# A change to a kernel

A Trainium2 kernel in raw Bass. Each change is traced through the code before it is run; then its result is given, and at the end why.

## The inputs

From the reference program:

~~~python
D_MODEL = 1024
BATCH = 1
SEQ = 256
DEPTH = 2
DEC_BATCH = 8
DEC_SEQ = 16
PAST_LEN = 512
CHUNK = 64
N_A = max(1, DEPTH // 2)
N_B = DEPTH - N_A
EPS = 1e-6
D_FF = 2816
PLE_DIM = 256
SSM_EXPAND = 2
D_INNER = SSM_EXPAND * D_MODEL
SSM_HEAD_DIM = 64
SSM_HEADS = D_INNER // SSM_HEAD_DIM
SSM_GROUPS = 4
SSM_HPG = SSM_HEADS // SSM_GROUPS
D_STATE = 128
CONV_W = 4
GN = SSM_GROUPS * D_STATE
CONV_DIM = D_INNER + 2 * GN
IN_A = D_INNER + CONV_DIM + SSM_HEADS
SSD_CHUNK = CHUNK
MLA_HEADS = 16
Q_LORA = 512
KV_LORA = 256
QK_NOPE = 64
QK_ROPE = 32
V_HEAD = 64
ROPE_BASE = 10000.0
ATTN_SCALE = (QK_NOPE + QK_ROPE) ** -0.5
Q_BLOCK = 128
kernel_name = 'yoco_ssd_mla_macaron_stream_step'
~~~

The reference program's inputs, by name, type and shape:

~~~text
x_prompt: float32 [1, 256, 1024]
x_sample: float32 [8, 16, 1024]
p_prompt: float32 [2, 1, 256, 256]
p_sample: float32 [2, 8, 16, 256]
state_conv: float32 [1, 8, 3, 3072]
state_ssm: float32 [1, 8, 32, 64, 128]
cache_kv_latent: float32 [8, 512, 256]
cache_k_rope: float32 [8, 512, 32]
ln_ffn1: float32 [2, 1024]
w1_gate: float32 [2, 1024, 2816]
w1_up: float32 [2, 1024, 2816]
w1_down: float32 [2, 2816, 1024]
ln_mix: float32 [2, 1024]
ln_ffn2: float32 [2, 1024]
w2_gate: float32 [2, 1024, 2816]
w2_up: float32 [2, 1024, 2816]
w2_down: float32 [2, 2816, 1024]
ln_ple: float32 [2, 1024]
w_ple_in: float32 [2, 256, 1024]
w_ple_gate: float32 [2, 1024, 1024]
a_in_proj: float32 [1, 1024, 5152]
a_conv_w: float32 [1, 4, 3072]
a_conv_b: float32 [1, 3072]
a_dt_bias: float32 [1, 32]
a_A_log: float32 [1, 32]
a_D: float32 [1, 32]
a_norm: float32 [1, 2048]
a_out_proj: float32 [1, 2048, 1024]
ln_kv: float32 [1024]
w_kv_a: float32 [1024, 288]
kv_norm: float32 [256]
kr_norm: float32 [32]
w_kv_b: float32 [256, 2048]
k_norm: float32 [64]
b_w_dq: float32 [1, 1024, 512]
b_q_norm: float32 [1, 512]
b_w_q_b: float32 [1, 512, 1536]
b_qn_nope: float32 [1, 64]
b_qn_rope: float32 [1, 32]
b_w_o: float32 [1, 1024, 1024]
~~~

## The kernel

This version passes the check below. Parts that the changes do not touch are left out, as marked.

~~~python
import concourse.bass as bass
from concourse import mybir
from contextlib import ExitStack
import numpy as np
F32 = mybir.dt.float32
F32R = mybir.dt.float32r
ALU = mybir.AluOpType
ACT = mybir.ActivationFunctionType
AX = mybir.AxisListType
P = 128
D_MODEL = 1024
SEQ, STREAMS, STEPS = 256, 8, 16
TOK = SEQ + STREAMS * STEPS
TT = TOK // P
KD = D_MODEL // P
# ... lines 16 to 24 left out
PAST = 512
KEYS = PAST + STEPS
MH, NOPE, ROPE, VH = 16, 64, 32, 64
QD = NOPE + ROPE
Q_LORA, KV_LORA = 512, 256
SCALE = (NOPE + ROPE) ** -0.5
# ... lines 31 to 37 left out
BASE, WIDTH = {}, []
# ... lines 39 to 57 left out
def build(nc, T):
    ctx = ExitStack()
    with ctx:
        def sb(name, shape, dt=F32, c=ctx):
            return c.enter_context(nc.sbuf_tensor(name, shape, dt))
        def sem(name):
            return ctx.enter_context(nc.semaphore(name))
        h = sb("h", [P, KD, TOK])
        xh = sb("xh", [P, KD, TOK], F32R)
        xl = sb("xl", [P, KD, TOK], F32R)
# ... lines 68 to 121 left out
            S = sb("S", [P, STREAMS, 512], F32, ssd)
# ... lines 123 to 134 left out
        with ExitStack() as mla:
# ... lines 136 to 138 left out
            Qs = sb("Qs", [P, STREAMS, MH, STEPS], F32, mla)
            with ExitStack() as split:
                wk = sb("wk", [P, 2, MH * NOPE], F32, split)
            wkl = sb("wkl", [P, 2, MH * NOPE], F32R, mla)
            wkh = sb("wkh", [P, 2, MH * NOPE], F32R, mla)
# ... lines 144 to 147 left out
            cTh = sb("cTh", [P, 2, 2, KEYS], F32R, mla)
# ... lines 149 to 151 left out
            krow = sb("krow", [P, TT, QD], F32, mla)
# ... lines 153 to 155 left out
            with ExitStack() as split:
                cTb = sb("cTb", [P, 2, 2, KEYS], F32, split)
            cTl = sb("cTl", [P, 2, 2, KEYS], F32R, mla)
            sq5 = sb("sq5", [P, 2, 512], F32, mla)
            rsn = sb("rsn", [P, MH], F32, mla)
            kn = sb("kn", [P, 2, 8 * QD], F32, mla)
            Pb = sb("Pb", [P, 2, 640], F32, mla)
            gq = sb("gq", [P, 3], F32, mla)
            sm = sb("sm", [P, 96], F32, mla)
# ... lines 165 to 182 left out
        rsT = std
        rsT2 = sqt
# ... lines 185 to 188 left out
        qgr = Pb[:, 0, 0:Q_LORA]
# ... lines 190 to 192 left out
        kraw = sq5[:, :, :].rearrange("p a c -> p (a c)")[0:3 * ROPE, 0:KEYS]
        def q_stack(b):
            return (xh if b < STREAMS // 2 else xl)[:, 2 * (b % 4):2 * (b % 4) + 2, SEQ:TOK]
        def k_stack(b):
            return wkh[0:3 * ROPE, b % 2, 0:KEYS]
# ... lines 198 to 204 left out
        filled = sem("filled")
# ... lines 206 to 295 left out
        rs_ev = sem("rs_ev")
        rs_st = sem("rs_st")
        rk_ld = [sem(f"rk_ld{i}") for i in range(2)]
        s_added = sem("s_added")
        cq_ready = sem("cq_ready")
        cq_std = sem("cq_std")
        cqn_ready = sem("cqn_ready")
        cq_turn_ps = sem("cq_turn_ps")
        cq_hi = sem("cq_hi")
        cq_lo = sem("cq_lo")
        q_sq = sem("q_sq")
        q_sum = sem("q_sum")
        q_std = sem("q_std")
        gq_ready = sem("gq_ready")
        qb_evac = sem("qb_evac")
        q_rows_ready = sem("q_rows_ready")
        q_turn_ps = sem("q_turn_ps")
        q_kept = sem("q_kept")
        w_ld = sem("w_ld")
        ex_ps = sem("ex_ps")
        key_sq = sem("key_sq")
        key_sum = sem("key_sum")
        key_std = sem("key_std")
        key_rows_ready = sem("key_rows_ready")
        key_turn_ps = sem("key_turn_ps")
        key_kept = sem("key_kept")
        vp_ps = sem("vp_ps")
        vp_ev = sem("vp_ev")
# ... lines 324 to 329 stand in the diff
        pt_ev = sem("pt_ev")
        po_ps = sem("po_ps")
        oh_ready = sem("oh_ready")
        ol_ready = sem("ol_ready")
        c_ld = [sem(f"c_ld{i}") for i in range(2)]
        rope_ld = sem("rope_ld")
        cn_ld = [sem(f"cn_ld{i}") for i in range(2)]
        sc_ps = sem("sc_ps")
        s_max_ready = sem("s_max_ready")
        s_exp_ready = sem("s_exp_ready")
        s_out_kept = sem("s_out_kept")
        s_head_ps = sem("s_head_ps")
        out_st = sem("out_st")
        mask_ld = sem("mask_ld")
        block = ctx.enter_context(nc.Block())
        MIX, PI, PG, KV, DQ, QB, WO = (BASE[x] for x in ("mix", "pi0", "pg0", "kv", "dq", "qb", "wo"))
        PIN_BANK, PG_BANK = (4, 5, 6, 0, 1, 2, 3, 4), (5, 6, 0, 1)
        KV_BANK = (2, 3, 5)
        ITEMS = 6
        EX_BANK = (0, 1, 4, 5)
        UNITS = 2 * STREAMS
        CRED = SLOTS
        IN_BANK = (6, 7, 1, 2, 6, 7, 6, 7, 6, 7)
        def in_block(g, b):
            return MIX + 1 + MIX_ORDER.index(("in", g, b))
        def out_block(g, b):
            return MIX + 1 + MIX_ORDER.index(("out", g, b))
        def f_bank(g, j):
# ... lines 358 to 364 left out
        def y_hi(g, k):
            return yh[:, k, :] if g < GROUPS - 1 else xh[:, 4 + k, :]
        def y_lo(g, k):
            return yl[:, k, :] if g < GROUPS - 1 else xl[:, 4 + k, :]
# ... lines 369 to 376 left out
        rs_rows = nc.dram_tensor("rs_rows", (STREAMS, MH, KEYS), F32, kind="Internal").ap()
        kr_rows = nc.dram_tensor("kr_rows", (ROPE, STREAMS * STEPS), F32, kind="Internal").ap()
        def rs_past(b0, b1, at, n):
            return bass.AP(rs_rows.tensor, b0 * MH * KEYS + at, [[KEYS, MH * (b1 - b0)], [1, n]])
        def rs_spread(u):
            return bass.AP(rs_rows.tensor, u * (MH // 2) * KEYS, [[KEYS, MH // 2], [0, STEPS], [1, KEYS]])
# ... lines 383 to 403 left out
        def _(pool):
            c = [KD]
            def step(ins):
                c[0] += 1
                ins.then_inc(sq_step, 1)
                pool.wait_ge(sq_step, c[0])
# ... lines 410 to 419 left out
            pool.memset(ones[:, :], 1.0).then_inc(filled, 1)
            pool.memset(xp[:, :, :], 0.0).then_inc(filled, 1)
# ... lines 422 to 429 left out
            pool.memset(Cm[:, :, :], 0.0).then_inc(filled, 1)
# ... lines 431 to 463 left out
            pool.memset(krow[:, :, :], 0.0).then_inc(filled, 1)
# ... lines 465 to 468 left out
            pool.dma_start(T["kr"], krow[:, :, NOPE:QD]).then_inc(out_st, 16)
# ... lines 470 to 475 left out
            pool.dma_start(wv[:], T["wv"]).then_inc(w_ld, 16)
            pool.wait_ge(gq_ready, 2)
            for e in range(4 * TT):
                t, H2, x, qr = e % TT, ROPE // 2, q_rope(e), q_rows(e)[:, :, NOPE:QD]
                xs_ = q_sin
                pool.wait_ge(qb_evac, e + 1)
                if e:
                    pool.wait_ge(q_rows_ready, e)
                pool.tensor_tensor(xs_, x, bc(sinr[:, t, :], (P, 4, ROPE), 1), ALU.mult)
                step(pool.tensor_tensor(qr, x, bc(cosr[:, t, :], (P, 4, ROPE), 1), ALU.mult))
                pool.tensor_tensor(qr[:, :, 0:H2], qr[:, :, 0:H2], xs_[:, :, H2:ROPE], ALU.subtract)
                pool.tensor_tensor(qr[:, :, H2:ROPE], qr[:, :, H2:ROPE], xs_[:, :, 0:H2], ALU.add).then_inc(q_rows_ready, 1)
            pool.wait_ge(out_st, 16 * 3)
            pool.wait_ge(cT_ready, 1)
            pool.dma_start(mk, T["mk"]).then_inc(mask_ld, 16)
            pool.dma_start(kr_rows, krT[NOPE:QD, SEQ:TOK]).then_inc(rope_ld, 16)
            pool.memset(Pb[:, :, KEYS:640], 0.0).then_inc(filled, 1)
            for b in range(STREAMS):
                if b >= 2:
                    pool.wait_ge(past_ps, 8 * (b - 1))
                pool.dma_start(cTb[:, b % 2, :, 0:PAST], T["cacheT"][b]).then_inc(c_ld[b % 2], 16)
                if b == 2:
                    pool.wait_ge(rs_ev, 1)
                    pool.dma_start(bass.AP(rs_rows.tensor, PAST, [[KEYS, MH], [MH * KEYS, STREAMS], [1, STEPS]]),
                                   rsT2[0:MH, P:2 * P]).then_inc(rs_st, 16)
                elif b == 3:
                    pool.wait_ge(stack_hi, 2)
# ... lines 503 to 511 stand in the diff
            def past_keys(b):
                if b < 2:
                    pool.wait_ge(past_ps, 8 * (STREAMS - 1 + b))
                    pool.dma_start(cTb[:, b, :, 0:PAST], T["cacheT"][b]).then_inc(c_ld[b], 16)
                else:
                    pool.wait_ge(qc_ps, 8)
                    pool.wait_ge(past_lo, STREAMS + b)
                    pool.dma_start(craw, T["cacheT"][b]).then_inc(c_ld[b % 2], 16)
            def past_rope(b):
                if b:
                    pool.wait_ge(stack_lo, 2 + b)
                else:
                    pool.wait_ge(rope_ld, 80)
                pool.dma_start(kraw[:, 0:PAST], T["krcT"][b]).then_inc(rope_ld, 16)
                pool.dma_start(kraw[:, PAST:KEYS], kr_spread(b)).then_inc(rope_ld, 16)
            def past_values(b):
                pool.wait_ge(po_ps, MH + 2 * max(b - 1, 0))
                pool.dma_start(cnat[:, b % 2], T["cache"][b]).then_inc(cn_ld[b % 2], 16)
                pool.dma_start(vnew[0:STEPS, b % 2, :], ckv[STEPS * b:STEPS * b + STEPS, 2, :]).then_inc(cn_ld[b % 2], 16)
            def past_rstd_rows(u):
                if u >= 2:
                    pool.wait_ge(s_added, u - 1)
# ... lines 534 to 539 stand in the diff
            past_rstd_rows(0)
            past_rstd_rows(1)
            pool.wait_ge(p_masked, MH)
            pool.memset(vnew, 0.0).then_inc(filled, 1)
            pool.wait_ge(filled, 6)
            past_values(0)
            past_values(1)
            pool.wait_ge(rs_ev, 3)
# ... lines 548 to 562 stand in the diff
            squares(6)
            pool.dma_start(praw, T["p"][1]).then_inc(p_ld, 16)
            squares(7)
            for k in range(KD):
                pool.wait_ge(h_new, 8 * NORMS + k + 1)
                pool.dma_start(T["y"][:, k, :], h[:, k, :]).then_inc(out_st, 16)
            pool.wait_ge(out_st, 16 * (3 + KD))
        @block.scalar
        def _(act):
            A = nc.scalar.activation
            c = [0]
            def step(ins):
                c[0] += 1
                ins.then_inc(act_chain, 1)
                act.wait_ge(act_chain, c[0])
            def hi_split(n, i=0):
                if n >= NBLK:
                    return
                r = n % SLOTS
                act.wait_ge(raw_loaded[r], i * 16 + 16 * (n // SLOTS + 1))
                act.wait_ge(blk, i * SLOTS + (n + 1))
                w = WIDTH[n]
                A(whi[:, r, 0:w], raw[:, r, 0:w], ACT.Copy).then_inc(hi_ready, 1)
            def norm_std(m):
                act.preload_act_table(ACT.Sqrt)
                act.wait_ge(ms_ready, m + (m < 5))
                A(std[:, :], bank[NORM_BANK[m]][:, 0:TOK], ACT.Sqrt, bias=EPS, scale=1.0 / D_MODEL).then_inc(std_ready, 1)
            def x_hi(m, k):
                act.wait_ge(h_new, 8 * m + k + 1)
                A(xh[:, k, :], h[:, k, :], ACT.Copy, scale=gains[:, m, k:k + 1]).then_inc(xh_ready, 1)
            def gate_up(u, m=None):
                base = BASE[f"gu{u}"]
                def pair(i, n0, last=False):
                    for j in range(2):
# ... lines 597 to 603 left out
                        A(ah[:, i * 2 + (n0 // 2 + j), :], tu[:, j, :], ACT.Copy).then_inc(ah_ready, 1)
# ... lines 605 to 611 left out
            def down(u, m):
                for j in range(KD):
                    if u % 2 and j == KD - 2:
                        act.wait_ge(p_ld, 16 * (4 + u // 2))
                        A(phi[:, :, :], praw, ACT.Copy).then_inc(ph_ready, 1)
# ... lines 617 to 619 left out
            def kx_hi(k):
                act.wait_ge(h_new, 32 + k + 1)
                A(kxh[:, k, :], h[:, k, :], ACT.Copy, scale=gains[:, NORMS, k:k + 1]).then_inc(kxh_ready, 1)
            def ple_act(l, m):
                for i in range(2):
# ... lines 625 to 629 left out
                    for jj in range(4):
                        A(pin[:, 4 * i + jj, :], bank[PIN_BANK[4 * i + jj]][:, 0:TOK], ACT.Copy).then_inc(pin_ready, 1)
# ... lines 632 to 638 left out
            for r in range(AHEAD):
                act.wait_ge(raw_loaded[r], 16)
                A(whi[:, r, 0:WIDTH[r]], raw[:, r, 0:WIDTH[r]], ACT.Copy).then_inc(hi_ready, 1)
# ... lines 642 to 660 left out
            def in_proj(g, b):
# ... lines 662 to 664 left out
                if b < 6:
                    ch = channels(g, b)
                    step(A(samp(xp[:, s, :])[:, :, 0:3], cstate[:, ch, :].rearrange("p (s t) -> p s t", t=3), ACT.Copy))
                    act.wait_ge(in_evac, 10 * g + b + 1)
                    A(cy[:, s, 0:CW], xp[:, s, 0:CW], ACT.Identity, bias=cw[:, ch, CONV_W:CONV_W + 1],
                      scale=cw[:, ch, 0:1]).then_inc(c0_ready, 1)
                    A(cout[:, ch, 0:3], xp[:, s, SEQ:SEQ + 3], ACT.Copy)
                    A(cout[:, ch, 3:27].rearrange("p (s t) -> p s t", t=3), samp(xp[:, s, :])[:, :, STEPS:STEPS + 3],
                      ACT.Copy).then_inc(cout_ready, 1)
# ... lines 674 to 677 left out
            def dt_exps():
# ... lines 679 to 681 left out
                A(dv[3], dv[2], ACT.Exp, scale=-1.0).then_inc(dt_act, 1)
                act.wait_ge(dt_dve, 2)
                A(dv[5], dv[4], ACT.Ln).then_inc(dt_act, 1)
            def decay_exps():
                act.wait_ge(ac_ps, 1)
                A(acsT[:, :], bank[4][0:HEADS, 0:TOK], ACT.Copy)
# ... lines 688 to 692 left out
            def seg_diff(g, t):
                act.wait_ge(seg_ld[t], 16 * (g + 1))
                for hh in range(HPG):
                    v = seg[:, t, tiles(hh)]
                    ins = A(v, v, ACT.Relu, bias=acs[:, t, HPG * g + hh:HPG * g + hh + 1], scale=-1.0)
                step(ins)
            def seg_exps(g):
                for t in range(TT):
                    A(seg[:, t, :], seg[:, t, :], ACT.Exp, scale=-1.0).then_inc(decay_ready, 1)
# ... lines 702 to 704 left out
            def y_split(g, i):
                act.wait_ge(y_ready, 4 * g + i + 1)
                A(y_hi(g, i), zs[:, i, :], ACT.Copy, scale=ang[:, 4 * g + i:4 * g + i + 1]).then_inc(yh_ready, 1)
# ... lines 708 to 760 left out
            A(std[:, :], bank[4][:, 0:TOK], ACT.Sqrt, bias=EPS, scale=1.0 / D_INNER).then_inc(y_std, 1)
# ... lines 762 to 780 left out
            def token_std(m, x):
                act.wait_ge(rt_ps, x + 1)
                A(rows[:, x, :], bank[4][:, 0:TT], ACT.Sqrt, bias=EPS, scale=1.0 / D_MODEL).then_inc(row_std, 1)
# ... lines 784 to 788 left out
            for t in range(TT):
# ... lines 790 to 792 left out
                A(rsc[:, t, 2:3], rsc[:, t, 0:1], ACT.Sqrt, bias=EPS, scale=1.0 / KV_LORA)
                A(rsc[:, t, 3:4], rsc[:, t, 1:2], ACT.Sqrt, bias=EPS, scale=1.0 / ROPE).then_inc(kv_std, 1)
            gate_up(2)
            act.wait_ge(cT_ps, 1)
            for k in range(2):
                A(cT[:, k, :], bank[5 + k][:, 0:TOK], ACT.Copy)
            A(krT[0:QD, :], bank[4][0:QD, 0:TOK], ACT.Copy).then_inc(cT_ready, 1)
# ... lines 800 to 803 left out
            for t in range(TT):
                act.wait_ge(cq_ready, t + 1)
                step(A(sq5[:, 0, :], cqr[:, t, :], ACT.Square, accum_out=rsc[:, t, 0:1]))
                A(rsc[:, t, 2:3], rsc[:, t, 0:1], ACT.Sqrt, bias=EPS, scale=1.0 / Q_LORA).then_inc(cq_std, 1)
            act.wait_ge(cq_turn_ps, 1)
            for k in range(4):
                A(xh[:, k, :], bank[4 + k][:, 0:TOK], ACT.Copy).then_inc(cq_hi, 1)
# ... lines 811 to 816 left out
            def q_evac(e):
                cg, t = divmod(e, TT)
                act.wait_ge(q_turn_ps, e + 1)
                src = bank[6 + e % 2][0:QD, :].rearrange("p (h t) -> p h t", h=4)
                if t < 2:
                    A(Qp[0:QD, 4 * cg:4 * cg + 4, tiles(t)], src, ACT.Copy, scale=gq[0:QD, 2:3]).then_inc(q_kept, 1)
                else:
                    A(Qs[0:QD, :, 4 * cg:4 * cg + 4, :],
                      bank[6 + e % 2][0:QD, :].rearrange("p (h b q) -> p b h q", h=4, q=STEPS),
                      ACT.Copy, scale=gq[0:QD, 2:3]).then_inc(q_kept, 1)
            act.wait_ge(gq_ready, 1)
            for cg in range(4):
# ... lines 829 to 831 left out
                for t in range(TT):
# ... lines 833 to 839 left out
                    A(sm[:, o + 8:o + 12], sm[:, o:o + 4], ACT.Sqrt, bias=EPS, scale=1.0 / NOPE)
                    A(sm[:, o + 12:o + 16], sm[:, o + 4:o + 8], ACT.Sqrt, bias=EPS, scale=1.0 / ROPE).then_inc(q_std, 1)
# ... lines 842 to 853 left out
            def key_evac(w):
                t, g = divmod(w, 2)
                act.wait_ge(key_turn_ps, w + 1)
                for x in range(2):
                    last = A(Kp[0:QD, 8 * g + 4 * x:8 * g + 4 * x + 4, tiles(t)],
                             bank[2 + x][0:QD, :].rearrange("p (h t) -> p h t", h=4), ACT.Copy)
                last.then_inc(key_kept, 1)
            key_square(0)
            for w in range(ITEMS):
# ... lines 863 to 866 left out
                A(sm[:, o + 8:o + 16], sm[:, o:o + 8], ACT.Sqrt, bias=EPS, scale=1.0 / NOPE).then_inc(key_std, 1)
# ... lines 868 to 870 left out
            for k in range(2):
                A(wkh[:, k, :], wk[:, k, :], ACT.Copy).then_inc(wk_hi, 1)
            for v in range(4):
                act.wait_ge(vp_ps, v + 1)
                A(Vp[:, v // 2, 512 * (v % 2):512 * (v % 2) + 512], bank[4 + v][:, :], ACT.Copy).then_inc(vp_ev, 1)
            def past_split(b):
                act.wait_ge(c_ld[b % 2], 16 * (b // 2 + 1))
                A(cTh[:, b % 2, :, 0:PAST], cTb[:, b % 2, :, 0:PAST], ACT.Copy).then_inc(past_hi, 1)
# ... lines 879 to 885 left out
            def p_exp(x):
                s, o = x % 2, 48 + 8 * (x % 2)
                act.wait_ge(p_max_ready, x + 1)
                A(Pb[:, s, 0:128], Pb[:, s, 0:128], ACT.Exp, bias=sm[:, o + 2:o + 3], scale=SCALE, accum_out=sm[:, o + 4:o + 5])
                A(Pb[:, s, 128:384], Pb[:, s, 128:384], ACT.Exp, bias=sm[:, o + 3:o + 4], scale=SCALE,
                  accum_out=sm[:, o + 5:o + 6]).then_inc(p_exp_ready, 1)
# ... lines 892 to 894 left out
            for x in range(MH):
# ... lines 896 to 899 left out
                if x == 1:
                    act.wait_ge(rs_turn_ps, 1)
                    A(rsT2[0:MH, P:2 * P], bank[2][0:MH, 0:P], ACT.Copy).then_inc(rs_ev, 1)
                act.wait_ge(pt_ps, x + 1)
                A(PT[:, 0:384], bank[6][:, 0:384], ACT.Copy).then_inc(pt_ev, 1)
                if x in (2, 4):
                    y = (xh, xl)[x // 4]
                    act.wait_ge(q_kept, 12)
                    A(y[NOPE:QD, :, SEQ:TOK], Qs[NOPE:QD, 2 * x - 4:2 * x, :, :].rearrange("p b h q -> p (b h q)").rearrange(
                        "p (k c) -> p k c", k=KD), ACT.Copy).then_inc(stack_hi, 1)
                if x == MH - 2:
                    act.wait_ge(past_sum, 48)
                    A(ksq[:, :, 0:6], ksq[:, :, 0:6], ACT.Sqrt, bias=EPS, scale=1.0 / NOPE).then_inc(past_std, 1)
                if x == MH - 1:
                    act.wait_ge(rs_turn_ps, 2)
                    A(rsT[0:6 * MH, :], bank[2][0:6 * MH, 0:3 * P], ACT.Copy)
                    A(rsT2[0:6 * MH, 0:P], bank[2][0:6 * MH, 3 * P:4 * P], ACT.Copy).then_inc(rs_ev, 1)
# ... lines 917 to 920 left out
                if x % 2:
                    act.wait_ge(po_ps, x + 1)
                    A(xh[:, x // 2, 0:SEQ], bank[7 if x // 2 % 2 else 3][:, 0:SEQ], ACT.Copy).then_inc(oh_ready, 1)
            def keys_split(b):
                s = b % 2
                act.wait_ge(c_ld[s], 16 * (STREAMS // 2 + b // 2 + 1))
                if b >= 2:
                    act.wait_ge(sc_ps, 2 * b - 2)
                A(cTh[:, s, :, 0:PAST], craw if b >= 2 else cTb[:, s, :, 0:PAST], ACT.Copy)
                A(cTh[:, s, :, PAST:KEYS], cT[:, :, SEQ + STEPS * b:SEQ + STEPS * b + STEPS], ACT.Copy).then_inc(past_hi, 1)
                act.wait_ge(rope_ld, 80 + 32 * (b + 1))
                A(k_stack(b), kraw, ACT.Copy).then_inc(stack_hi, 1)
            act.wait_ge(past_sum, 8 * STREAMS)
            A(ksq[:, :, 6:8], ksq[:, :, 6:8], ACT.Sqrt, bias=EPS, scale=1.0 / NOPE).then_inc(past_std, 1)
            keys_split(0)
            for j in range(8):
                act.wait_ge(qc_ps, j + 1)
                for k in range(2):
                    ins = A(QCh[:, k, :, 2 * j:2 * j + 2, :],
                            bank[j % 4][:, tiles(k, 2 * P)].rearrange("p (h b q) -> p b h q", h=2, b=STREAMS), ACT.Copy)
                ins.then_inc(qc_hi, 1)
            act.preload_act_table(ACT.Exp)
            act.wait_ge(rs_turn_ps, 3)
            act.wait_ge(rs_st, 16 * 3)
            A(rsT[0:2 * MH, :], bank[4][0:2 * MH, 0:3 * P], ACT.Copy)
            A(rsT2[0:2 * MH, 0:P], bank[4][0:2 * MH, 3 * P:4 * P], ACT.Copy).then_inc(rs_ev, 1)
            def s_exp(u):
                s, o = u % 2, 64 + 8 * (u % 2)
# ... lines 949 to 954 stand in the diff
                if g == 0 and b >= 2:
                    act.wait_ge(po_ps, MH + 2 * b - 2)
                A(PTs[:, b % 2, 0:4, tiles(g)], bank[6].rearrange("p (k q) -> p k q", k=4), ACT.Copy)
                A(PTs[:, b % 2, 4, tiles(g)], bank[0][:, 0:P], ACT.Copy).then_inc(pt_ev, 1)
            def s_latent(n):
                b, k = divmod(n, 2)
                act.wait_ge(po_ps, MH + n + 1)
# ... lines 962 to 973 stand in the diff
            act.wait_ge(sc_ps, UNITS)
            for b in range(AHEAD):
                hi_split(WO + b)
            for n in range(UNITS - 2, UNITS):
                s_latent(n)
            for x in range(MH // 2):
                act.wait_ge(s_head_ps, x + 1)
                A(xh[:, x, SEQ:TOK], bank[x % 2][:, 0:P], ACT.Copy).then_inc(oh_ready, 1)
            for b in range(8):
                hi_split(WO + b + 3)
            act.wait_ge(blk, CRED + WO + 8)
            for k in range(KD):
                x_hi(6, k)
            gate_up(3, 6)
            down(3, 7)
            ple_act(1, 7)
        @block.vector
        def _(dve):
            V = nc.vector
            c = [0]
            def step(ins):
                c[0] += 1
                ins.then_inc(dve_chain, 1)
                dve.wait_ge(dve_chain, c[0])
            def lo_split(n, i=0):
                if n >= NBLK:
                    return
# ... lines 1001 to 1004 left out
            def norm_rstd(m):
                dve.wait_ge(std_ready, m + (m < 5))
                V.reciprocal(rstd[:, m % 2, :], std[:, :]).then_inc(rstd_ready, 1)
                dve.wait_ge(rstd_ready, m + (m < 5))
            def x_lo(m, k):
                dve.wait_ge(xh_ready, 8 * m + k + 1)
                V.scalar_tensor_tensor(out=xl[:, k, :], in0=h[:, k, :], scalar=gains[:, m, k:k + 1],
                                       in1=xh[:, k, :].bitcast(F32), op0=ALU.mult, op1=ALU.subtract).then_inc(xl_ready, 1)
# ... lines 1013 to 1096 left out
            dve.wait_ge(filled, 2)
# ... lines 1098 to 1126 left out
            def dt_step(i):
# ... lines 1128 to 1130 left out
                if i == 0:
# ... lines 1132 to 1134 left out
                    step(V.reciprocal(dv[6], dv[4]))
# ... lines 1136 to 1155 left out
            def b_rows(g):
# ... lines 1157 to 1160 left out
                dve.wait_ge(filled, 3)
# ... lines 1162 to 1254 left out
            for g in range(GROUPS):
# ... lines 1256 to 1272 left out
                elif not last:
# ... lines 1274 to 1310 left out
            step(V.reciprocal(rstd[:, 0, :], std[:, :]))
# ... lines 1312 to 1342 left out
            def token_rows(x):
                dve.wait_ge(row_std, x + 1)
                V.reciprocal(rows[:, x, :], rows[:, x, :]).then_inc(rows_ready, 1)
# ... lines 1346 to 1355 left out
            dve.wait_ge(filled, 4)
            for t in range(TT):
                dve.wait_ge(kv_std, t + 1)
                step(V.reciprocal(rsc[:, t, 4:6], rsc[:, t, 2:4]))
# ... lines 1360 to 1364 left out
                kr = krow[:, t, NOPE:QD]
# ... lines 1366 to 1378 left out
            for t in range(TT):
                dve.wait_ge(cq_std, t + 1)
                step(V.reciprocal(rsc[:, t, 4:5], rsc[:, t, 2:3]))
# ... lines 1382 to 1387 left out
            for k in range(4):
                dve.wait_ge(cq_hi, k + 1)
                V.tensor_tensor(xl[:, k, :], bank[4 + k][:, 0:TOK], xh[:, k, :].bitcast(F32), ALU.subtract).then_inc(cq_lo, 1)
            def q_sums(e):
# ... lines 1392 to 1394 left out
                V.reduce_sum(sm[:, o:o + 4], v[:, :, 0:NOPE], axis=AX.X)
                V.reduce_sum(sm[:, o + 4:o + 8], v[:, :, NOPE:QD], axis=AX.X).then_inc(q_sum, 1)
            for cg in range(4):
# ... lines 1398 to 1400 left out
                for t in range(TT):
# ... lines 1402 to 1408 left out
                    step(V.reciprocal(sm[:, o + 16:o + 24], sm[:, o + 8:o + 16]))
# ... lines 1410 to 1415 left out
                    V.tensor_tensor(x, src[:, :, NOPE:QD], bc(sm[:, o + 20:o + 24], (P, 4, ROPE), 2), ALU.mult)
                    V.tensor_tensor(q[:, :, 0:NOPE], src[:, :, 0:NOPE], bc(sm[:, o + 16:o + 20], (P, 4, NOPE), 2),
# ... lines 1418 to 1420 left out
            def key_sums(w):
                o = 48 + 24 * (w % 2)
                dve.wait_ge(key_sq, w + 1)
                V.reduce_sum(sm[:, o:o + 8], sq5[:, w % 2, :].rearrange("p (h d) -> p h d", h=8), axis=AX.X).then_inc(key_sum, 1)
            key_sums(0)
            for w in range(ITEMS):
# ... lines 1427 to 1430 left out
                if w >= 4:
                    V.reciprocal(rsn[:, 8 * (w - 4):8 * (w - 4) + 8], sm[:, o + 8:o + 16]).then_inc(key_rows_ready, 1)
                    continue
                step(V.reciprocal(sm[:, o + 16:o + 24], sm[:, o + 8:o + 16]))
# ... lines 1435 to 1440 left out
                V.tensor_copy(kv_[:, :, NOPE:QD], bc(krow[:, w // 2, NOPE:QD], (P, 8, ROPE), 1))
                V.tensor_tensor(kv_[:, :, 0:NOPE], src, bc(sm[:, o + 16:o + 24], (P, 8, NOPE), 2), ALU.mult).then_inc(key_rows_ready, 1)
# ... lines 1443 to 1454 left out
                             axis=AX.X).then_inc(past_sum, 1)
            def p_max(x):
                s, o = x % 2, 48 + 8 * (x % 2)
                dve.wait_ge(qk_ps, x + 1)
                if x >= 2:
                    dve.wait_ge(pt_ps, x - 1)
                V.tensor_tensor(Pb[:, s, 0:384], bank[4 + s][:, 0:384], mk, ALU.add).then_inc(p_masked, 1)
                dve.wait_ge(p_masked, x + 1)
                V.reduce_max(sm[:, o:o + 1], Pb[:, s, 0:128], axis=AX.X)
                step(V.reduce_max(sm[:, o + 1:o + 2], Pb[:, s, 128:384], axis=AX.X))
                V.tensor_scalar(sm[:, o + 2:o + 4], sm[:, o:o + 2], -SCALE, None, ALU.mult).then_inc(p_max_ready, 1)
            past_split(0)
            past_split(1)
            dve.wait_ge(mask_ld, 16)
            p_max(0)
            for x in range(MH):
                s, o = x % 2, 48 + 8 * (x % 2)
                if x + 1 < MH:
                    p_max(x + 1)
                dve.wait_ge(p_exp_ready, x + 1)
                step(V.reciprocal(sm[:, o + 6:o + 8], sm[:, o + 4:o + 6]))
                V.tensor_scalar(Pb[:, s, 0:128], Pb[:, s, 0:128], sm[:, o + 6:o + 7], None, ALU.mult)
                V.tensor_scalar(Pb[:, s, 128:384], Pb[:, s, 128:384], sm[:, o + 7:o + 8], None, ALU.mult).then_inc(p_ready, 1)
                for i in range(4):
                    past_sums(4 * x + i)
                    if i == 1 and x % 2 and 2 <= x // 2 + 1 < STREAMS:
                        past_split(x // 2 + 1)
# ... lines 1482 to 1492 stand in the diff
                    dve.wait_ge(oh_ready, x // 2 + 1)
                    V.tensor_tensor(xl[:, x // 2, 0:SEQ], bank[7 if x // 2 % 2 else 3][:, 0:SEQ],
                                    xh[:, x // 2, 0:SEQ].bitcast(F32), ALU.subtract).then_inc(ol_ready, 1)
            def keys_split(b):
                s = b % 2
                new = slice(SEQ + STEPS * b, SEQ + STEPS * b + STEPS)
                dve.wait_ge(past_hi, STREAMS + b + 1)
                V.tensor_tensor(cTl[:, s, :, 0:PAST], craw if b >= 2 else cTb[:, s, :, 0:PAST], cTh[:, s, :, 0:PAST].bitcast(F32),
                                ALU.subtract)
                V.tensor_tensor(cTl[:, s, :, PAST:KEYS], cT[:, :, new], cTh[:, s, :, PAST:KEYS].bitcast(F32),
                                ALU.subtract).then_inc(past_lo, 1)
                lo = slice(ROPE, 2 * ROPE)
                dve.wait_ge(stack_hi, 2 + b + 1)
                V.tensor_tensor(k_stack(b)[lo, :], kraw[lo, :], k_stack(b)[lo, :].bitcast(F32), ALU.subtract).then_inc(stack_lo, 1)
            dve.wait_ge(past_std, 2)
            V.reciprocal(ksq[:, :, 6:8], ksq[:, :, 6:8]).then_inc(past_rstd, 1)
            keys_split(0)
            for j in range(8):
                dve.wait_ge(qc_hi, j + 1)
                for k in range(2):
                    ins = V.tensor_tensor(QCl[:, k, :, 2 * j:2 * j + 2, :],
                                          bank[j % 4][:, tiles(k, 2 * P)].rearrange("p (h b q) -> p b h q", h=2, b=STREAMS),
                                          QCh[:, k, :, 2 * j:2 * j + 2, :].bitcast(F32), ALU.subtract)
                ins.then_inc(qc_ev, 1)
            def s_max(u):
                s, o = u % 2, 64 + 8 * (u % 2)
                p, r = (t[:, s, 0:KEYS].rearrange("p (a t) -> p a t", a=2) for t in (Pb, kn))
                dve.wait_ge(pt_ps, MH + max(u - 1, 0))
                dve.wait_ge(rk_ld[s], 16 * (u // 2 + 1))
                dve.wait_ge(sc_ps, u + 1)
                step(V.tensor_tensor(p, pair[1][:, :, 0:KEYS // 2], r, ALU.mult))
                V.tensor_tensor(p, p, pair[2][:, :, 0:KEYS // 2], ALU.add).then_inc(s_added, 1)
                dve.wait_ge(s_added, u + 1)
# ... lines 1526 to 1540 stand in the diff
            for x in range(MH // 2):
                dve.wait_ge(oh_ready, MH // 2 + x + 1)
                V.tensor_tensor(xl[:, x, SEQ:TOK], bank[x % 2][:, 0:P], xh[:, x, SEQ:TOK].bitcast(F32),
                                ALU.subtract).then_inc(ol_ready, 1)
            for b in range(8):
                lo_split(WO + b + 3)
                dve.wait_ge(blk, CRED + WO + b + 1)
                V.tensor_tensor(h[:, b, :], h[:, b, :], bank[2 + b % 4][:, 0:TOK], ALU.add).then_inc(h_new, 1)
            for k in range(KD):
                x_lo(6, k)
            gate_up(3, 6)
            down(3, 7)
            ple_dve(1, 7)
        @block.tensor
        def _(pe):
            M = nc.tensor.matmul
            def product(out, r, k0, k1, mh_, ml_, first, last):
                for k in range(k0, k1):
                    ws = slice(k * P, (k + 1) * P)
                    M(out, whi[:, r, ws], mh_(k), start=first and k == k0, stop=False)
                    M(out, whi[:, r, ws], ml_(k), start=False, stop=False)
                    ins = M(out, wlo[:, r, ws], mh_(k), start=False, stop=last and k == k1 - 1)
                return ins
            def row_product(out, r, w0, w, xh_, xl_, first, last):
                M(out, xh_, whi[:, r, w0:w0 + w], start=first, stop=False)
                M(out, xh_, wlo[:, r, w0:w0 + w], start=False, stop=False)
                return M(out, xl_, whi[:, r, w0:w0 + w], start=False, stop=last)
            def weights(n, i=0):
# ... lines 1569 to 1572 left out
            X = (lambda k: xh[:, k, :], lambda k: xl[:, k, :])
# ... lines 1574 to 1607 left out
            def ple_pe(l, m):
                pe.wait_ge(pl_ready, l + 1)
                for i in range(2):
                    n = BASE[f"pi{l}"] + i
                    weights(n)
                    for jj in range(4):
                        if i and jj == 3:
                            pe.wait_ge(pin_ready, 8 * l + 1)
                        elif i or jj == 3:
# ... lines 1617 to 1632 left out
            pe.wait_ge(filled, 1)
# ... lines 1634 to 1643 left out
            def in_proj(g, b):
# ... lines 1645 to 1648 left out
                elif g and b >= 2:
                    pe.wait_ge(y_evac, 4 * (g - 1) + b)
                elif g:
                    pe.wait_ge(in_evac, 10 * g - 1 + b)
                product(bank[IN_BANK[b]][:, 0:TOK], n % SLOTS, 0, KD, *X, True, True).then_inc(blk, 1)
            def out_proj(g, b):
                n = out_block(g, b)
                weights(n)
                for x in range(2):
# ... lines 1658 to 1660 left out
                    elif g == GROUPS - 2 and b >= 2:
# ... lines 1662 to 1739 left out
            def sample_states(g, r):
# ... lines 1741 to 1743 left out
                elif r == 1 and g == GROUPS - 1:
                    pe.wait_ge(in_evac, 10 * GROUPS)
                elif g == GROUPS - 1:
                    pe.wait_ge(state_ready, 8 * g + 4)
                elif r < 3:
# ... lines 1749 to 1756 left out
            for g in range(GROUPS):
# ... lines 1758 to 1772 left out
                elif not last:
# ... lines 1774 to 1777 left out
                elif not last:
# ... lines 1779 to 1836 left out
            for t in range(TT):
                for k in range(2):
                    nc.tensor.transpose(bank[5 + k][:, tiles(t)], ckv[:, t, tiles(k)], ident[:, :])
                ins = nc.tensor.transpose(bank[4][0:QD, tiles(t)], krow[:, t, :], ident[:, :])
            ins.then_inc(cT_ps, 1)
            down(2, 5)
            for b in range(4):
                weights(DQ + b)
                for kk in range(2):
                    k = 2 * b + kk
                    pe.wait_ge(xl_ready, 40 + k + 1)
                    for t in range(TT):
                        ins = row_product(bank[t][:, :], (DQ + b) % SLOTS, 512 * kk, 512, xh[:, k, tiles(t)],
                                          xl[:, k, tiles(t)], k == 0, k == KD - 1)
# ... lines 1851 to 1859 left out
            def q_transpose(e):
# ... lines 1861 to 1863 left out
                for hh in range(4):
                    ins = nc.tensor.transpose(bank[6 + e % 2][0:QD, tiles(hh)], q_rows(e)[:, hh, :], ident[:, :])
                ins.then_inc(q_turn_ps, 1)
            for cg in range(4):
                if cg >= 2:
                    pe.wait_ge(qb_evac, 3 * (cg - 1))
                for b in range(2):
                    n = QB + 2 * cg + b
                    weights(n)
                    for kk in range(2):
# ... lines 1874 to 1876 left out
                        for t in range(TT):
                            ins = row_product(bank[3 * (cg % 2) + t][:, 0:384], n % SLOTS, 384 * kk, 384, xh[:, k, tiles(t)],
                                              xl[:, k, tiles(t)], k == 0, k == 3)
# ... lines 1880 to 1882 left out
                    elif b == 1 and cg:
# ... lines 1884 to 1901 left out
            for w in range(ITEMS):
                if w + 3 < ITEMS:
                    expand(w + 3)
                if w < 4:
# ... lines 1906 to 1908 left out
                    for hh in range(8):
                        ins = nc.tensor.transpose(bank[2 + hh // 4][0:QD, tiles(hh % 4)], kn[:, w % 2, QD * hh:QD * hh + QD], ident[:, :])
# ... lines 1911 to 1920 left out
            def p_scores(x):
# ... lines 1922 to 1924 left out
                M(out[:, 0:128], Qp[0:QD, x, 0:128], Kp[0:QD, x, 0:128], start=True, stop=True)
                M(out[:, 128:384], Qp[0:QD, x, 128:256], Kp[0:QD, x, 0:256], start=True, stop=True).then_inc(qk_ps, 1)
            def rs_turn(out, b0, b1):
                for st in range(4):
                    ins = nc.tensor.transpose(out[0:MH * (b1 - b0), tiles(st)], ksq[:, st, b0:b1, :].rearrange("p b h -> p (b h)"),
# ... lines 1930 to 1946 left out
            for x in range(MH):
# ... lines 1948 to 1951 left out
                pe.wait_ge(p_ready, x + 1)
                for j in range(3):
                    ins = nc.tensor.transpose(bank[6][:, tiles(j)], Pb[:, x % 2, tiles(j)], ident[:, :])
                ins.then_inc(pt_ps, 1)
                past_expand(4 * x + 2)
                pe.wait_ge(pt_ev, x + 1)
                if x % 2 == 0 and x >= 4:
                    pe.wait_ge(ol_ready, x // 2 - 1)
                if x == 0:
                    nc.tensor.transpose(bank[2][0:MH, 0:P], rsn[:, :], ident[:, :]).then_inc(rs_turn_ps, 1)
                elif x == MH - 1:
                    pe.wait_ge(past_rstd, 3)
                    rs_turn(bank[2], 0, 6)
                o = bank[7 if x // 2 % 2 else 3][VH * (x % 2):VH * (x % 2) + VH, :]
                v0, v1 = (Vp[:, k, VH * x:VH * x + VH] for k in range(2))
                M(o[:, 0:128], v0, PT[:, 0:128], start=True, stop=True)
                M(o[:, 128:256], v0, PT[:, 128:256], start=True, stop=False)
                M(o[:, 128:256], v1, PT[:, 256:384], start=False, stop=True).then_inc(po_ps, 1)
                past_expand(4 * x + 3)
            pe.wait_ge(wkT_ld, 64)
            pe.wait_ge(ol_ready, MH // 2)
            pe.wait_ge(past_sq, 8 * STREAMS)
            for j in range(8):
                if j >= 4:
                    pe.wait_ge(qc_ev, j - 3)
                for k in range(2):
                    for hh in range(2):
                        x = 2 * j + hh
                        ins = M(bank[j % 4][:, tiles(2 * k + hh)], wkT[0:QD, x, tiles(k)], Qs[0:QD, :, x, :], start=True, stop=True)
                ins.then_inc(qc_ps, 1)
            pe.wait_ge(past_rstd, 4)
            rs_turn(bank[4], 6, 8)
            pe.wait_ge(stack_lo, 2)
            pe.wait_ge(qc_ev, 8)
            pe.wait_ge(rs_ev, 3)
            def s_scores(u):
                b, g = divmod(u, 2)
                s = b % 2
                if g == 0:
                    pe.wait_ge(past_lo, STREAMS + b + 1)
                    pe.wait_ge(stack_lo, 2 + b + 1)
                if u:
                    pe.wait_ge(s_added, u)
                for a in range(2):
                    t, out = slice(264 * a, 264 * a + 264), pair[1][:, a, 0:264]
                    for k in range(2):
                        qh, ql = (q[:, k, b, 8 * g:8 * g + 8, :].rearrange("p h q -> p (h q)") for q in (QCh, QCl))
                        M(out, qh, cTh[:, s, k, t], start=k == 0, stop=False)
                        M(out, qh, cTl[:, s, k, t], start=False, stop=False)
                        M(out, ql, cTh[:, s, k, t], start=False, stop=k == 1)
                for a in range(2):
                    ins = M(pair[2][:, a, 0:264], q_stack(b)[0:3 * ROPE, g, :], k_stack(b)[:, 264 * a:264 * a + 264],
                            start=True, stop=True)
                ins.then_inc(sc_ps, 1)
            def s_values(n):
                b, c = divmod(n, 2)
                pe.wait_ge(pt_ev, MH + 2 * b + 2)
                pe.wait_ge(cn_ld[b % 2], 32 * (b // 2 + 1))
                if b:
                    pe.wait_ge(s_out_kept, n - 1)
                for j in range(5):
                    v = cnat[:, b % 2, j, tiles(c)] if j < 4 else vnew[:, b % 2, tiles(c)]
                    ins = M(bank[1 if c else 7][:, 0:256], v, PTs[:, b % 2, j, :], start=j == 0, stop=j == 4)
                ins.then_inc(po_ps, 1)
            s_scores(0)
            for u in range(UNITS):
# ... lines 2018 to 2021 left out
                pe.wait_ge(p_ready, MH + u + 1)
                pe.wait_ge(pt_ev, MH + u)
                for j in range(5):
                    ins = nc.tensor.transpose(bank[6][:, tiles(j)] if j < 4 else bank[0][:, 0:P], Pb[:, u % 2, tiles(j)], ident[:, :])
# ... lines 2026 to 2049 left out
def kernel(**inp):
    import concourse.bacc as bacc
    from concourse.bass_utils import run_bass_kernel_spmd
    A = {k: np.asarray(v) for k, v in inp.items()}
    f32 = np.float32
    stream = np.zeros((NBLK, P, 1024), f32)
    def put(stage, blocks, first=0):
        b0 = BASE[stage] + first
        for j, w in enumerate(blocks):
            stream[b0 + j, :, :w.shape[-1]] = w
# ... lines 2060 to 2123 left out
    pad = np.ones(P - NOPE, f32)
    arr["gq"] = np.stack([np.concatenate([A["b_qn_nope"][0], pad]), np.concatenate([A["k_norm"], pad])], 1)
    wkv = A["w_kv_b"].reshape(2, P, MH, NOPE + VH)
    arr["wk"] = wkv[..., :NOPE].transpose(1, 0, 2, 3).reshape(P, 2, -1)
    arr["wv"] = wkv[..., NOPE:].transpose(1, 0, 2, 3).reshape(P, 2, -1)
    arr["wkT"] = np.zeros((QD, MH, KV_LORA), f32)
    arr["wkT"][:NOPE] = A["w_kv_b"].reshape(KV_LORA, MH, NOPE + VH)[..., :NOPE].transpose(2, 1, 0)
# ... lines 2131 to 2161 left out
~~~

## The check

Each version is built for the chip and then run in the instruction-level simulator with its race detector on. The run must end, and the outputs must be finite and agree with the reference within bounds. A version can fail by a data race, a semaphore race, a deadlock, NaN or inf, wrong values, a read of memory that it has not written, or a refusal by the build. The simulator fills memory that was never written with NaN and refuses most reads of bytes that still belong to an earlier tile.

## Change 1, to the kernel above

~~~diff
--- before.py
+++ after.py
@@ -324,6 +324,7 @@
         qk_ps = sem("qk_ps")
         p_masked = sem("p_masked")
         p_max_ready = sem("p_max_ready")
+        p_sum_ready = sem("p_sum_ready")
         p_exp_ready = sem("p_exp_ready")
         p_ready = sem("p_ready")
         pt_ps = sem("pt_ps")
@@ -503,9 +504,6 @@
                     for x in (xh, xl):
                         for r in range(2):
                             pool.dma_start(x[ROPE * r:ROPE * r + ROPE, :, SEQ:TOK], x[NOPE:QD, :, SEQ:TOK]).then_inc(rope_ld, 16)
-            pool.wait_ge(rs_ev, 2)
-            pool.dma_start(rs_past(0, 6, 0, 3 * P), rsT[0:6 * MH, :]).then_inc(rs_st, 16)
-            pool.dma_start(rs_past(0, 6, 3 * P, P), rsT2[0:6 * MH, 0:P]).then_inc(rs_st, 16)
             for x in range(0, MH, MH // 4):
                 pool.wait_ge(qk_ps, x + MH // 4)
                 pool.dma_start(wkT[0:QD, x:x + MH // 4], T["wkT"][:, x:x + MH // 4]).then_inc(wkT_ld, 16)
@@ -534,6 +532,9 @@
                 pool.dma_start(kn[:, u % 2, 0:KEYS], rs_spread(u)).then_inc(rk_ld[u % 2], 16)
             past_keys(0)
             past_rope(0)
+            pool.wait_ge(rs_ev, 2)
+            pool.dma_start(rs_past(0, 6, 0, 3 * P), rsT[0:6 * MH, :]).then_inc(rs_st, 16)
+            pool.dma_start(rs_past(0, 6, 3 * P, P), rsT2[0:6 * MH, 0:P]).then_inc(rs_st, 16)
             past_keys(1)
             pool.wait_ge(rs_st, 16 * 3)
             pool.wait_ge(past_sum, 8 * STREAMS)
@@ -548,15 +549,17 @@
             pool.dma_start(rs_past(6, 8, 0, 3 * P), rsT[0:2 * MH, :]).then_inc(rs_st, 16)
             pool.dma_start(rs_past(6, 8, 3 * P, P), rsT2[0:2 * MH, 0:P]).then_inc(rs_st, 16)
             past_rope(1)
+            past_keys(2)
+            past_rope(2)
             for u in range(2, UNITS):
-                b = u // 2 + 1
-                if u % 2 == 0 and b < STREAMS:
-                    past_keys(b)
-                    past_rope(b)
+                b = u // 2
                 if u == 12:
                     pool.wait_ge(rs_st, 16 * 5)
                 past_rstd_rows(u)
-                if u % 2 and b < STREAMS:
+                if u % 2 == 0 and b + 2 < STREAMS:
+                    past_keys(b + 2)
+                    past_rope(b + 2)
+                if u % 2 and b >= 2:
                     past_values(b)
             pool.wait_ge(cn_ld[1], 32 * 4)
             pool.wait_ge(cn_ld[1], 16 * 4)
@@ -949,6 +952,10 @@
                 act.wait_ge(s_max_ready, u + 1)
                 A(Pb[:, s, 0:KEYS], Pb[:, s, 0:KEYS], ACT.Exp, bias=sm[:, o + 2:o + 3], scale=SCALE,
                   accum_out=sm[:, o + 4:o + 5]).then_inc(s_exp_ready, 1)
+            def s_scale(u):
+                s, o = u % 2, 64 + 8 * (u % 2)
+                act.wait_ge(p_sum_ready, u + 1)
+                A(Pb[:, s, 0:KEYS], Pb[:, s, 0:KEYS], ACT.Copy, scale=sm[:, o + 5:o + 6]).then_inc(p_ready, 1)
             def s_turned(u):
                 b, g = divmod(u, 2)
                 act.wait_ge(pt_ps, MH + u + 1)
@@ -962,12 +969,14 @@
                 A(OL[:, k, b, :, :], bank[1 if k else 7][:, 0:256].rearrange("p (h q) -> p h q", h=MH),
                   ACT.Copy).then_inc(s_out_kept, 1)
             s_exp(0)
+            s_scale(0)
             keys_split(1)
             for u in range(UNITS):
                 if u >= 2:
                     s_latent(u - 2)
                 if u + 1 < UNITS:
                     s_exp(u + 1)
+                    s_scale(u + 1)
                 s_turned(u)
                 if u % 2 == 0 and 2 <= u // 2 + 2 < STREAMS:
                     keys_split(u // 2 + 2)
@@ -1482,11 +1491,11 @@
                     if x == MH - 2 and i < 3:
                         dve.wait_ge(past_std, 1)
                         V.reciprocal(ksq[:, :, 2 * i:2 * i + 2], ksq[:, :, 2 * i:2 * i + 2]).then_inc(past_rstd, 1)
-                    if x == 6 and i in (1, 3):
-                        y = (xh, xl)[i // 2]
+                    if x in (6, 8) and i == 1:
+                        y, b0 = ((xh, 0), (xl, 4))[x // 8]
                         dve.wait_ge(rope_ld, 80)
                         V.tensor_tensor(y[NOPE:QD, :, SEQ:TOK],
-                                        Qs[NOPE:QD, 4 * (i // 2):4 * (i // 2) + 4, :, :].rearrange("p b h q -> p (b h q)").rearrange(
+                                        Qs[NOPE:QD, b0:b0 + 4, :, :].rearrange("p b h q -> p (b h q)").rearrange(
                                             "p (k c) -> p k c", k=KD), y[NOPE:QD, :, SEQ:TOK].bitcast(F32),
                                         ALU.subtract).then_inc(stack_lo, 1)
                 if x % 2:
@@ -1526,15 +1535,15 @@
                 step(V.reduce_max(sm[:, o:o + 1], Pb[:, s, 0:KEYS], axis=AX.X))
                 V.tensor_scalar(sm[:, o + 2:o + 3], sm[:, o:o + 1], -SCALE, None, ALU.mult).then_inc(s_max_ready, 1)
             s_max(0)
-            keys_split(1)
             for u in range(UNITS):
                 s, o = u % 2, 64 + 8 * (u % 2)
                 dve.wait_ge(s_exp_ready, u + 1)
-                step(V.reciprocal(sm[:, o + 5:o + 6], sm[:, o + 4:o + 5]))
-                V.tensor_scalar(Pb[:, s, 0:KEYS], Pb[:, s, 0:KEYS], sm[:, o + 5:o + 6], None, ALU.mult).then_inc(p_ready, 1)
+                V.reciprocal(sm[:, o + 5:o + 6], sm[:, o + 4:o + 5]).then_inc(p_sum_ready, 1)
                 if u + 1 < UNITS:
                     s_max(u + 1)
-                if u % 2 == 0 and 2 <= u // 2 + 2 < STREAMS:
+                if u == 0:
+                    keys_split(1)
+                elif u % 2 and u // 2 + 2 < STREAMS:
                     keys_split(u // 2 + 2)
             for b in range(AHEAD):
                 lo_split(WO + b)
~~~

### Trace

1. The diff, in order.
   - A new semaphore `p_sum_ready`.
   - Pool: the `rs_ev` 2 wait and two `rs_past(0, 6, ...)` stores move from before the `wkT` loads to after `past_rope(0)`.
   - Pool loop: `past_keys(2)` and `past_rope(2)` are hoisted. Keys and rope of b+2 now follow `past_rstd_rows(u)` at even u, and `past_values(b)` comes at odd u with b = u//2.
   - Scalar: new `s_scale(u)` scales `Pb[:, s, 0:KEYS]` and increments `p_ready`.
   - Vector, head loop: the low stack parts sit at x = 6 and x = 8.
   - Vector, unit loop: only the reciprocal remains, and `keys_split` moves to after `s_max(1)` and then to odd u.

2. Semaphore count. One is added. The Trainium skill's overview gives 256 per NeuronCore, but many creating lines are left out, so no total can be formed. The growth is one.

3. Moved stores: does anything read `rs_rows` too early? `past_rstd_rows(0)` still follows `pool.wait_ge(rs_st, 16 * 3)`, after the new place of the stores. The three stores are the b == 2 one and these two, so 48 means all of them. Scalar overwrites `rsT` for `rs_ev` 3 only after its own `rs_st` 48 wait. Both hold.

4. The removed `rs_ev` 2 wait also delayed other DMAs.
   - `wkT` slices x..x+3 now rest on `qk_ps >= x+4`. The memory under `wkT` is in left-out lines. Its slices of 4 heads by 256 columns match Qp and Kp, whose heads are finished at that count. By then Pool has also passed `past_ps` 48 at b = 7. The unseen alias stays a small risk.
   - `past_keys(0)` writes `cTb` slot 0 after `past_ps` 56. Stream 6's expansions are then done, and so are the splits feeding them.
   - `past_rope(0)` writes `kraw` inside `sq5` after `rope_ld` 80. Four of those five DMAs waited for `stack_hi` 2, issued by Scalar at x = 4, after the key items. Do the past squares use `sq5`? Their lines are left out. The wait `past_sum` 64 before the first `kn` row load suggests `kn` is their buffer, but no printed line settles it.

5. Low stacks. `((xh, 0), (xl, 4))[x // 8]`: x = 6 gives index 0, xh with streams 0..3; x = 8 gives index 1, xl with streams 4..7. Scalar's high parts put `Qs[.., 0:4]` in xh at x = 2 and 4:8 in xl at x = 4, so the pairing is right. `rope_ld` 80 precedes both, so the row copies have read the old high part. `stack_lo` reaches 2 before `keys_split(0)` brings 3. The columns SEQ:TOK are disjoint from the head outputs at 0:SEQ.

6. `s_scale` operands: an SBUF fp32 tile, ACT.Copy, with a [P,1] scale from `sm`. This is the form `x_hi` uses. The ScalarE page puts copy in every table set, so Exp stays loaded. The result is Pb times 1/sum, as before.

7. Same-engine read after write on Pb: does `s_scale(u)` see finished exps? `s_exp` increments `s_exp_ready`; Vector waits u+1, writes `sm[o+5]` and increments `p_sum_ready`; Scalar waits u+1. The chain passes through completions, so Pb, the accumulator and the reciprocal are all ordered.

8. Reuse of slots.
   - Unit 2 rewrites `Pb[:, 0]` in `s_max(2)` after `pt_ps >= MH+1`. That transpose waited for `p_ready >= MH+1`, now given by `s_scale(0)`.
   - `sm[69]`, read by `s_scale(0)`, is rewritten by the reciprocal of unit 2, later than `s_max(2)` on Vector and hence under the same wait.
   - Unit 1's columns are 72..77, apart from 64..69.
   - Unit 15 has no successor.

9. `p_ready` now has two incrementing engines. Vector gives 1..16, Scalar 17..32. `s_max(0)` waits `pt_ps >= 16`, whose last transpose waited `p_ready` 16, and `s_scale(0)` comes after that through `s_max_ready` and `p_sum_ready`. No wait for 16 or less can be met by Scalar's increments.

10. Deadlock, first trips.
    - Vector: `s_max(0)`, reciprocal 0, `s_max(1)`, `keys_split(1)`. `s_max(1)` needs `sc_ps` 2, and `s_scores(1)` needs only `s_added` 1 and stream 0. Row loads 0 and 1 come earlier on Pool.
    - Scalar: `s_exp(0)`, `s_scale(0)`, `keys_split(1)`, which needs `rope_ld` 144 from `past_rope(1)`. Pool reaches that after `rs_ev` 3 and `stack_lo` 3.
    - Pool then waits `past_lo` 10 and `stack_lo` 4, both from Vector's `keys_split(1)`.
    - Vector u = 1: reciprocal 1, `s_max(2)` (row load 2 needs `s_added` 1 and follows `past_rope(2)`), then `keys_split(2)`. Scalar does its half at u = 0 after `s_scale(1)` and `s_turned(0)`. `s_scale(1)` needs reciprocal 1, which stands before `s_max(2)`. No cycle.

11. Middle trip. Pool u = 4: row load 4, then keys and rope 4, which need `past_lo` 12 and `stack_lo` 6 from Vector's `keys_split(3)` at u = 3. That follows `s_max(4)`, whose row load has just been issued. Scalar's half at its u = 2 needs `past_keys(3)` from Pool u = 2, and `sc_ps` 4. Row load 5 then serves `s_max(5)` at Vector u = 4, and `s_scores(6)` finds `keys_split(3)` done. This closes too.

12. Values. Streams 2..7 load at Pool u = 5, 7, ..., 15, so none is missed. Stream 2 is wanted by `s_latent(4)` at Scalar u = 6. Pool u = 5 needs `s_added` 4 and `po_ps` MH+2, both earlier. For stream 7, u = 15 needs `s_added` 14 and `po_ps` MH+12, while `s_latent(14)` comes after Scalar's loop. The slot b%2 is free once stream b-2 has been multiplied, as `MH + 2 * max(b - 1, 0)` says. The placement of `s_values` is partly left out, but its wait for `pt_ev` MH+2b+2 puts it past these needs.

13. Last key trip. Vector splits 2..7 at u = 1..11, Scalar at u = 0..10, and Pool loads 3..7 at u = 2..10. The `rope_ld` total is 80 + 256 = 336, which equals the final wait.

14. Single buffers. `craw` is overwritten for b = 3 after `past_lo` 11, when both halves of split 2 have read it. `kraw` waits for `stack_lo` 2+b, the later of its two readers. `k_stack` and `cTh` slots wait for `sc_ps >= 2b-2`, covering stream b-2's last unit 2b-3. Each load semaphore has only its intended loads in flight, since a following load waits for the consumer. Streams 6 and 7's rstd rows still wait for `rs_st` 80 at u = 12.

15. Weighing: no printed line yields a fault. The riskiest new access is the in-place scaling of Pb on Scalar, closed by `act.wait_ge(p_sum_ready, u + 1)` before it and `pe.wait_ge(p_ready, MH + u + 1)` after it. The residual doubt is the hidden memory under `wkT` and `sq5`, which lost the `rs_ev` 2 wait. The forecast is a pass.

Verdict before the run: it passes the check (chance of passing: 84 in 100).

### Result

The version failed with a data race.

~~~text
RaceCondition: Single-core race (core 0)
READ(Pb) without proper synchronization with prior op WRITE(Pb) which is Pool instruction #199, but this READ is only synchronized with Pool instructions through #196.
Prior Instruction I-495 :  PL Memset out=[dt.float32@Pb_set+528:[[1280, 128], [640, 2], [1, 112]]] mode=Const constant=0  update:S[filled]++1
Current Instruction I-11699 :  PE Matmult out=[dt.float32@pair0_set:[[1024, 128], [1, 128]]] in=[dt.float32@ident_set:[[128, 128], [1, 128]], dt.float32@Pb_set+512:[[1280, 128], [1, 128]]] start_tensor_calc=True stop_tensor_calc=True is_transpose=True tile_size=(128, 128) tile_position=(0, 0)  update:S[pt_ps]++1
~~~

## Trying a fix

The message: the PE transpose of `Pb` from column 512, 128 wide, reads the pad at 528 to 639 that Pool #199, the memset of `Pb[:, :, KEYS:640]`, zeroes; PE is ordered only behind Pool #196. Before, Vector's `keys_split(1)` preceded unit 0's `p_ready`. It hung on Scalar's half, on `rope_ld` 144, on `past_rope(1)`, which Pool issues after `filled` 6. Now `s_scale(0)` raises `p_ready` to 17 before either `keys_split(1)`, and row loads 0 and 1 precede Pool's `filled` wait. Unit 1 keeps the order, since Scalar runs `keys_split(1)` before `s_scale(1)`. PE needs its own order behind the memset; moving `keys_split(1)` back would undo the change. Count 6 is the last one, so no increment is left uncounted.

~~~diff
--- before.py
+++ after.py
@@ -1994,4 +1994,5 @@
             pe.wait_ge(qc_ev, 8)
             pe.wait_ge(rs_ev, 3)
+            pe.wait_ge(filled, 6)
             def s_scores(u):
                 b, g = divmod(u, 2)
~~~

The wait puts every transpose of the unit loop behind both late memsets, the pad of `Pb` and `vnew`. Pool reaches the sixth increment after row loads 0 and 1 and `p_masked` 16, none of which needs a unit score, so no cycle arises. The remaining risk is a later fault that this stop at unit 0 hid, likely in memory shared through left-out lines. A pass is favoured. Chance of passing: 80 in 100.

The patched version passed the check.

The run confirms that the wait closes the reported race and that the check finds no further fault; the check runs in a simulator, not on a chip. It cures the fault. Count 6 asks slightly more than the pad needs, since the `vnew` memset is waited for too, and PE gives up starting scores before it. "moving `keys_split(1)` back would undo the change" overstates: that would undo one part of it. A wait for `filled` 6 on Scalar before `s_scale(0)` would also have reached PE, through `p_ready` 17, so the wait need not stand on PE itself.

## Why change 1 failed

A wait on an instruction's completion count orders its writes; issuing later work from the same engine does not. The Trainium skill's GPSIMD page says that completion gates what waits on the instruction's semaphore and does not hold back the next Pool instruction. Before the change, the padding was protected only through Pool's own wait on `filled`.

For the chip, the missing edge is therefore real in principle. The memset is issued before all the past-key work, so stale bytes look improbable.

The trace in hindsight. Step 10 ran `s_exp(0)`, `s_scale(0)`, `keys_split(1)` by hand, but only in search of a deadlock. It never asked which orderings the old place of `keys_split(1)` had carried into `p_ready` 17.

Steps 7 and 8 hold for what they ask, but they look only at `Pb[:, s, 0:KEYS]`, columns 0 to 527, while PE transposes five tiles, 640 columns. Listing the printed waits on `filled` would have shown PE waiting for 1, Vector for up to 4, and Pool alone for 6.

Step 15 closed the scaling of Pb with `pe.wait_ge(p_ready, MH + u + 1)`. In unit 0 that wait orders the scaled columns and no longer the padding. Its "no printed line yields a fault" is false: the memset of the pad, the five transposes and the moved `keys_split(1)` are all printed. Step 4's doubts about `wkT` and `sq5` did not bear on this result, and the patched version passed without touching them.

To carry over. When a semaphore's increment moves to another engine or ahead of a block, list every write its consumer reads, padding memsets included, and find the completion wait that still reaches each one. A DMA issued by Pool after a memset does not show that the memset completed.
